# A change to a kernel

A Trainium2 kernel in Tile. Each change is traced through the code before it is run; then its result is given, and at the end why.

## The inputs

From the reference program:

~~~python
D_MODEL = 1024
BATCH = 1
SEQ = 1024
DEPTH = 2
GRID_W = 64
CTX_LEN = 256
HD = 64
D_A = D_MODEL // 2
D_B = D_MODEL - D_A
H_A = D_A // (2 * HD)
H_B = D_B // HD
QBLK = 128
WIN_R = 8
WIN_C = 16
ROPE_THETA = 10000.0
D_RNN = D_MODEL
N_RG_BLOCKS = 8
RG_BW = D_RNN // N_RG_BLOCKS
RG_C = 8.0
CONV_RNN = 4
D_FF = ((8 * D_MODEL // 3 + 127) // 128) * 128
CONV_FFN = 3
N_EVEN = (DEPTH + 1) // 2
N_ODD = DEPTH // 2
DEEPNORM_ALPHA = (2 * DEPTH) ** 0.25
DEEPNORM_BETA = (8 * DEPTH) ** -0.25
NORM_EPS = 1e-5
kernel_name = 'hybrid_diffattn_natten_rglru_dit'
_drawn_inputs = setup_inputs
def setup_inputs(seed: int = 0) -> dict:
    key = jax.random.key(seed)
    keys = list(jax.random.split(key, 40))
    f32 = jnp.float32
    def nrm(shape, scale):
        return jax.random.normal(keys.pop(), shape, f32) * scale
    u = jax.random.uniform(keys.pop(), (N_ODD, 2, D_RNN), f32, 0.81, 0.998)
    s = u ** (1.0 / RG_C)
    beta = DEEPNORM_BETA
    return {
        'x': nrm((BATCH, SEQ, D_MODEL), 1.0),
        'c': nrm((BATCH, D_MODEL), 1.0),
        'ctx': nrm((BATCH, CTX_LEN, D_MODEL), 1.0),
        'c_ctx': nrm((D_MODEL,), 1.0),
        'ada_w': nrm((DEPTH, D_MODEL, 6 * D_MODEL), 0.5 * D_MODEL ** -0.5),
        'ada_b': nrm((DEPTH, 6 * D_MODEL), 0.01),
        'ln1_g': 1.0 + nrm((DEPTH, D_MODEL), 0.02),
        'ln1_b': nrm((DEPTH, D_MODEL), 0.02),
        'ln2_g': 1.0 + nrm((DEPTH, D_MODEL), 0.02),
        'ln2_b': nrm((DEPTH, D_MODEL), 0.02),
        'ffn_w_up': nrm((DEPTH, D_MODEL, 2 * D_FF), D_MODEL ** -0.5),
        'ffn_conv_w': nrm((DEPTH, CONV_FFN, 2 * D_FF), CONV_FFN ** -0.5),
        'ffn_conv_b': nrm((DEPTH, 2 * D_FF), 0.01),
        'ffn_w_down': nrm((DEPTH, D_FF, D_MODEL), beta * D_FF ** -0.5),
        'att_w_in': nrm((N_EVEN, D_MODEL, 3 * (D_A + D_B)), D_MODEL ** -0.5),
        'att_w_out': nrm((N_EVEN, D_A + D_B, D_MODEL), beta * (D_A + D_B) ** -0.5),
        'diff_lq1': nrm((N_EVEN, HD), 0.1),
        'diff_lk1': nrm((N_EVEN, HD), 0.1),
        'diff_lq2': nrm((N_EVEN, HD), 0.1),
        'diff_lk2': nrm((N_EVEN, HD), 0.1),
        'diff_subln_g': 1.0 + nrm((N_EVEN, 2 * HD), 0.02),
        'na_rpb': nrm((N_EVEN, H_B, 2 * WIN_R - 1, 2 * WIN_C - 1), 0.02),
        'rnn_w_in': nrm((N_ODD, D_MODEL, 2 * D_RNN), D_MODEL ** -0.5),
        'rnn_conv_w': nrm((N_ODD, CONV_RNN, D_RNN), CONV_RNN ** -0.5),
        'rnn_conv_b': nrm((N_ODD, D_RNN), 0.01),
        'rg_a_param': jnp.log(s) - jnp.log1p(-s),
        'rg_wa': nrm((N_ODD, 2, N_RG_BLOCKS, RG_BW, RG_BW), RG_BW ** -0.5),
        'rg_ba': nrm((N_ODD, 2, N_RG_BLOCKS, RG_BW), 0.01),
        'rg_wx': nrm((N_ODD, 2, N_RG_BLOCKS, RG_BW, RG_BW), RG_BW ** -0.5),
        'rg_bx': nrm((N_ODD, 2, N_RG_BLOCKS, RG_BW), 0.01),
        'rnn_w_out': nrm((N_ODD, D_RNN, D_MODEL), beta * D_RNN ** -0.5),
    }
def setup_inputs(seed=0):
    import zlib
    import numpy as np
    out = dict(_drawn_inputs(seed))
    spreads = {}
    factors = {'ctx': 3.754,
     'ada_b': 5.01,
     'ffn_conv_b': 34.593,
     'diff_lq1': 8.0,
     'diff_lk1': 8.0,
     'diff_lq2': 8.0,
     'diff_lk2': 8.0,
     'diff_subln_g': 52.436,
     'na_rpb': 64.0,
     'rnn_conv_b': 8.0,
     'rg_ba': 64.0,
     'rg_bx': 64.0}
    for name, (base, spread) in spreads.items():
        noise = np.random.default_rng([zlib.crc32(name.encode()), seed]).standard_normal(out[name].shape)
        drawn = base * np.exp(spread * noise) if base else spread * noise
        out[name] = jnp.asarray(drawn.astype(out[name].dtype))
    for name, factor in factors.items():
        out[name] = (out[name] * factor).astype(out[name].dtype)
    return out
~~~

## The kernel

This version passes the check below. Parts that the changes do not touch are left out, as marked.

~~~python
import itertools
from functools import partial
from contextlib import ExitStack
import numpy as np
import concourse.bass as bass
import concourse.tile as tile
from concourse import mybir
F32 = mybir.dt.float32
F32R = mybir.dt.float32r
AF = mybir.ActivationFunctionType
ALU = mybir.AluOpType
AX = mybir.AxisListType
PSUM = bass.MemoryType.PSUM
DRAM = bass.MemoryType.DRAM
P = 128
D = 1024
KD = D // P
TL = 1024
TC = 256
T = TL + TC
NT = T // P
NTL = TL // P
GW = 64
DFF = 2816
KF = DFF // P
ALPHA = float(np.float32((2 * 2) ** 0.25))
EPS = 1e-5
LAM0 = 0.8 - 0.6
NEG = -1e30
CHUNKS = ((0, 512), (512, 512), (1024, 256))
LCHUNKS = CHUNKS[:2]
KEEP = 2
KEEP_LAST = 3
FINISH = "PPPPMMDD"
C_LN = 0
C_FC = C_LN + 64
C_RC = C_FC + 352
C_RG = C_RC + 40
C_END = C_RG + 48
class Kernel:
    def __init__(self, nc, tc, es, a):
# ... lines 42 to 47 left out
        self.ring = self.pool(es, "ring", 3)
        self.aring = None
        d = es.enter_context(tc.tile_pool(name="dram", bufs=1, space=DRAM))
        self.qk_s = [d.tile([P, T], F32, name=f"qk_s{i}", tag=f"qk_s{i}") for i in range(16)]
        self.v_s = d.tile([NT, P, D], F32, name="v_s", tag="v_s")
        self.att_s = d.tile([KD, P, T], F32, name="att_s", tag="att_s")
        self.g_s = d.tile([KF, P, T], F32, name="g_s", tag="g_s")
        self.x_s = [d.tile([NT, P, D], F32, name=f"x_s{i}", tag=f"x_s{i}") for i in range(3)]
        self.gate_s = d.tile([2, 2, KD, 2, P], F32, name="gate_s", tag="gate_s")
        self.r_s = d.tile([KD, P, TL], F32, name="r_s", tag="r_s")
    def pool(self, es, name, bufs, space=bass.MemoryType.SB, **kw):
        return es.enter_context(self.tc.tile_pool(name=name, bufs=bufs, space=space,
                                                  reuse_waits="tile", **kw))
    def ld(self, out, in_):
        i = self.nc.sync.dma_start(out=out, in_=in_)
        if self.ld_key:
            self.in_turn(self.ld_key, i)
    def st(self, out, in_):
        return self.nc.sync.dma_start(out=out, in_=in_)
    def in_turn(self, key, first, last=None):
        if key in self.turns:
            self.after(first, self.turns[key])
        self.turns[key] = last or first
    def after(self, ins, prev):
        self.tc.add_manual_dep(ins.ins, prev.ins.name, mybir.DependencyInfo(
            mybir.DependencyClass.NoSync, mybir.DependencyReason.DATA), reason="order")
    def split(self, raw, h, l, sub=None):
        self.cast = self.nc.scalar.copy(h, raw)
        (sub or self.nc.vector).tensor_sub(l, raw, h.bitcast(F32))
    def load_split(self, pool, src, shape, tag, rbufs, bufs, sub=None, cast=None):
        raw = pool.tile(shape, F32, name=tag + "r", tag=tag + "r", bufs=rbufs)
        h = pool.tile(shape, F32R, name=tag + "h", tag=tag + "q", bufs=bufs)
        l = pool.tile(shape, F32R, name=tag + "l", tag=tag + "q", bufs=bufs)
        self.ld(raw, src)
        if cast is None:
            self.split(raw, h, l, sub)
        else:
            cast.tensor_copy(h, raw)
            sub.tensor_sub(l, raw, h.bitcast(F32))
        return h, l
    def weight(self, src, shape=(P, KD, P), sub=None, cast=None):
        return self.load_split(self.ring, src, list(shape), "w", 3, 6, sub or self.nc.gpsimd, cast)
    def mm3(self, out, a, b, first=True, last=True, **kw):
        mm = self.nc.tensor.matmul
        i = mm(out, a[0], b[0], start=first, stop=False, **kw)
        mm(out, a[0], b[1], start=False, stop=False, **kw)
        j = mm(out, a[1], b[0], start=False, stop=last, **kw)
        if self.pe_key:
            self.in_turn(self.pe_key, i, j)
    def bcast_row(self, tile_, row):
        self.ld(tile_, row.to_broadcast([P, row.shape[-1]]))
    def setup(self):
        nc, c, a = self.nc, self.const, self.a
        craw = c.tile([P, KD, 2], F32, name="craw")
        self.ld(craw, a["cc"])
        cs = c.tile([P, KD, 2], F32, name="cs")
        nc.scalar.activation(cs, craw, AF.Silu)
        self.s4 = c.tile([P, KD, 4], F32R, name="s4")
        nc.scalar.copy(self.s4[:, :, 0:2], cs)
        nc.vector.tensor_sub(self.s4[:, :, 2:4], cs, self.s4[:, :, 0:2].bitcast(F32))
        self.sel = c.tile([5, 2], F32, name="sel")
        self.ld(self.sel, a["sel"])
        self.ident = c.tile([P, P], F32, name="ident")
        self.cv = c.tile([P, C_END], F32, name="cv")
        self.mhalf = c.tile([P, 1], F32, name="mhalf")
        nc.gpsimd.memset(self.mhalf, -0.5)
        self.modc = [c.tile([P, 6, KD, 2], F32, name=f"modc{l}") for l in range(2)]
        self.modA = [c.tile([P, KD, 2], F32, name=f"modA{i}") for i in range(3)]
        self.modB = [c.tile([P, KD, 2], F32, name=f"modB{i}") for i in range(3)]
    def setup2(self, tmp):
# ... lines 118 to 120 left out
        lq = tmp.tile([P, 4, 64], F32, name="lq")
        self.ld(lq, a["lqk"].unsqueeze(0).to_broadcast([P, 4, 64]))
        self.gv = c.tile([P, 1], F32, name="gv")
        self.ld(self.gv, a["subln"])
        nc.vector.tensor_scalar_mul(self.gv, self.gv, 1.0 - LAM0)
        lp = tmp.tile([P, 2, 64], F32, name="lp")
        ls = c.tile([P, 2], F32, name="ls")
        self.nlam = c.tile([P, 1], F32, name="nlam")
# ... lines 129 to 133 left out
    def lnv(self, l, which):
        return self.cv[:, C_LN + (l * 4 + which) * 8:C_LN + (l * 4 + which) * 8 + 8]
    def fold(self, i, l_ln, ln, l_mod, sh, sc, n=2):
        nc = self.nc
        g = self.lnv(l_ln, ln).unsqueeze(2).to_broadcast([P, KD, n])
        b = self.lnv(l_ln, ln + 1).unsqueeze(2).to_broadcast([P, KD, n])
        m = self.modc[l_mod]
        A, B = self.modA[i][:, :, :n], self.modB[i][:, :, :n]
        nc.vector.tensor_mul(A, m[:, sc, :, :n], g)
        nc.vector.tensor_mul(B, m[:, sc, :, :n], b)
        nc.vector.tensor_add(B, B, m[:, sh, :, :n])
    def ada(self, pool, jobs, b):
        nc = self.nc
        nr = max(2 if l == 0 or part < 2 else 1 for l, part in jobs)
        rows = pool.tile([P, nr, D], F32, name="c_rows")
        self.ld(rows, self.a["c_rows"][:nr].unsqueeze(0).to_broadcast([P, nr, D]))
        nc.scalar.activation(rows, rows, AF.Silu)
        bias = pool.tile([P, 2, 6, KD], F32, name="ada_b")
        self.ld(bias, self.a["ada_b"])
        for l, part in jobs:
            n = 2 if l == 0 or part < 2 else 1
            assert n <= nr
            sums = pool.tile([P, KD, 2], F32, name="sums", tag="sums", bufs=2)
            for k in range(KD):
                w = self.ring.tile([P, D], F32, name="wr", tag="wr")
# ... lines 159 to 168 left out
            if part in (2, 5):
                row = (pool.tile([KD, 2, P], F32, name="row", tag="row") if n == 2 else
                       self.ln.tile([P, 512], F32, name="m", tag="m", bufs=2)[:KD, :2 * P].rearrange(
# ... lines 172 to 178 left out
    def rows_to_channels(self, pool, ps, bias, dsts):
        nc = self.nc
        rows = pool.tile([5, 512], F32, name="ada_rows", tag="ada_rows", bufs=2)
# ... lines 182 to 196 left out
    def alloc_h(self, es, **kw):
        pool = self.pool(es, "h", 1, **kw)
        self.hh = pool.tile([P, KD, T], F32R, name="hh")
        self.hl = pool.tile([P, KD, T], F32R, name="hl")
    def alloc_q(self, es, ctx):
        pool = self.pool(es, "hq", 1, side="right")
        two = lambda name, w=(KD // 2, 512): tuple(pool.tile([P, *w], F32R, name=name + i) for i in "hl")
        self.q = {n: two(n) for n in ("b11", "b21", "b22")}
        self.hc = two("hc", (KD, TC)) if ctx else None
        self.es12 = ExitStack()
        p12 = self.pool(self.es12, "m12", 1, side="right")
        self.m12 = [p12.tile([P, 512], F32, name=f"m12{k}", tag=f"m12{k}") for k in range(KD // 2)]
    def modulate_q(self, ys, t0, fold):
# ... lines 210 to 212 left out
        A, B = self.modA[fold], self.modB[fold]
        for k in range(KD):
# ... lines 215 to 218 left out
            m = (self.m12[k][:, c0:c0 + n] if raw else
                 self.ln.tile([P, 512], F32, name="m", tag="m", bufs=2)[:, :n])
# ... lines 221 to 227 left out
    def sums(self, es):
# ... lines 229 to 233 left out
        tiles = {(n, k): pool.tile([P, 2, 512], F32R, name=n, tag=f"{n}{k}")
                 for n in ("t1", "t2", "t3", "t4") for k in K if n != "t4" or k < 2}
        pool_t = self.pool(es_t, "tq", 1)
        tmp = lambda: pool_t.tile([P, 512], F32, name="tq", tag="tq", bufs=2)
        def parts(n, k, t, sub):
            o = tiles[n, k]
            self.split(t, o[:, 0], o[:, 1], sub)
        def t2(k):
            t, (h, l) = tmp(), part("b11", k)
            nc.vector.tensor_add(t, self.m12[k], h)
            nc.vector.tensor_add(t, t, l)
            parts("t2", k, t, nc.vector)
            return t
        def t4(k, t):
            h, l = part("b21", k)
            nc.vector.tensor_sub(t, h, t)
            nc.vector.tensor_add(t, t, l)
            parts("t4", k, t, nc.gpsimd if k % 2 else nc.vector)
# ... lines 252 to 268 left out
        for k in (2, 3):
            tiles["t4", k] = pool.tile([P, 2, 512], F32R, name="t4", tag=f"t4{k}")
# ... lines 271 to 274 left out
    def block(self, out, w, c0, cn, more=()):
        more = iter(more)
        for k in range(KD):
            self.mm3(out, (w[0][:, k], w[1][:, k]),
                     (self.hh[:, k, c0:c0 + cn], self.hl[:, k, c0:c0 + cn]), k == 0, k == KD - 1)
            next(more, None)
    def qkv(self, esa):
        nc, a = self.nc, self.a
        with ExitStack() as es:
# ... lines 284 to 286 left out
            with ExitStack() as es1:
                vp = self.pool(es1, "vproj", 1)
                wv = []
                def w_v(half, k):
                    raw = self.ring.tile([P, 512], F32, name="wvr", tag="wr")
                    h = vp.tile([P, 512], F32R, name="wvh", tag=f"wvh{k}")
                    lo = vp.tile([P, 512], F32R, name="wvl", tag=f"wvl{k}")
                    self.ld(raw, a["w_v"][half, k])
                    self.split(raw, h, lo, nc.gpsimd)
                    wv.append((h, lo))
                def v_part(half, t, ps, ks):
                    sl = slice(t * P, (t + 1) * P)
                    for k in ks:
                        self.mm3(ps, (hh[:, k, sl], hl[:, k, sl]), wv[8 * half + k], k == 0,
                                 k == KD - 1)
                    if k == KD - 1:
                        v = vp.tile([P, 512], F32, name="v", tag="v", bufs=2)
                        nc.scalar.copy(v, ps)
                        self.st(self.v_s[t, :, half * 512:half * 512 + 512], v)
                self.ld_key, self.pe_key = "start", "start_pe"
                for q in range(4):
                    rows = self.banks(7)
                    for c in range(4):
                        raw = self.sets[0].tile([P, 2, 512], F32, name="ada_raw",
                                                tag=("kh0", "kh1", "kl0", "kl1", "v")[(4 * q + c) % 5])
                        w = [self.ring.tile([P, 2, 512], F32R, name="w" + i, tag="wq", bufs=6)
# ... lines 313 to 331 left out
                    for k in (2 * q, 2 * q + 1):
                        xr = self.sets[0].tile([P, T], F32, name="x_raw",
# ... lines 334 to 358 left out
            with ExitStack() as es1:
                qp = self.pool(es1, "qkproj", 1)
                more = self.ada(qp, [(0, p) for p in (2, 3, 4, 5)] + [(1, 0), (1, 1)], 0)
                cos = qp.tile([P, TL], F32, name="cos")
                sin = qp.tile([P, TL], F32, name="sin")
# ... lines 364 to 368 left out
                for n, i in enumerate((0, 4, 1, 5, 2, 6, 3, 7, 8, 12, 9, 13, 10, 14, 11, 15)):
# ... lines 370 to 379 left out
                    q = qp.tile([P, T], F32, name="q", tag="q")
# ... lines 381 to 387 left out
                    if i < 8:
                        rot = qp.tile([P, TL], F32, name="rot", tag="rot")
# ... lines 390 to 398 left out
    def heads(self, n, out, sub=None):
# ... lines 400 to 403 left out
        v = pool.tile([P, NT, P], F32, name="v", tag="v")
        out.append((parts, v))
        for m in range(2):
            rows = slice(m * 64, m * 64 + 64)
            qr = pool.tile([P, T], F32, name="qr", tag="qr")
            kr = pool.tile([P, T], F32, name="kr", tag="kr")
# ... lines 410 to 412 left out
            qs = pool.tile([P, T], F32R, name="qs", tag=f"qs{m}")
            kh = pool.tile([P, T], F32R, name="kh", tag=f"kh{m}")
            kl = pool.tile([P, T], F32R, name="kl", tag=f"kl{m}")
            parts.append((qs, kh, kl))
            yield
            self.dve(nc.vector.tensor_copy(qs, qr))
            self.pl(nc.gpsimd.tensor_sub(qs[64:128], qr[64:128], qs[64:128].bitcast(F32)))
            yield
            self.dve(nc.vector.tensor_copy(kh, kr))
            if sub is None:
                self.pl(nc.gpsimd.tensor_sub(kl, kr, kh.bitcast(F32)))
            else:
                sub.tensor_sub(kl, kr, kh.bitcast(F32))
        self.ld(v, self.v_s[:, :, n * P:(n + 1) * P].rearrange("t p e -> p t e"))
    def dve(self, ins):
        self.in_turn("att_dve", ins)
    def pl(self, ins):
        self.in_turn("att_pool", ins)
    def act(self, *args, **kw):
        self.in_turn("att_act", self.nc.scalar.activation(*args, **kw))
    def mm(self, *args, **kw):
        self.in_turn("att_pe", self.nc.tensor.matmul(*args, **kw))
    def turn(self, out, in_):
        self.in_turn("att_pe", self.nc.tensor.transpose(out, in_, self.ident))
    def room(self):
        self.rooms = self.rooms % 4 + 1
        i = self.rooms - 1
        return (self.pool_p if i < 2 else self.pool_a).tile([P, T], F32, name="p", tag=f"p{i % 2}")
    def scores(self, out, parts, tq, k0, n):
        qs, kh, kl = parts
        q = qs[:, tq:tq + P]
        self.mm(out, q, kh[:, k0:k0 + n], start=True, stop=False)
        self.mm(out, q, kl[:, k0:k0 + n], start=False, stop=True)
    def attention(self):
        with ExitStack() as es:
            self.pool_a = self.pool(es, "att", 1)
            d = self.diff
            n = NatAttention(self, d.heads)
            units = [(d, h, b) for h in range(4) for b in range(NTL + 1)]
            nd = len(units)
            units += [(n, h, j, m) for h in range(4) for j in range(NTL + 1) for m in range(2)
                      if j < NTL or m == 0]
            steps = [self.first] + [o.unit(*u) for o, *u in units[1:]]
            due = []
            def s(i, n=1):
                if 0 <= i < len(units):
                    for _ in range(n):
                        next(steps[i], None)
            def done(i):
                if 0 <= i < nd and units[i][2] == NTL:
                    due.append((i + (3 if i < nd - 1 else 6), units[i][0].finish(units[i][1])))
            def f(i, n=1):
                if due and due[0][0] <= i:
                    for _ in range(n):
                        if next(due[0][1], 0) == 0:
                            due.pop(0)
                            break
            for i in range(nd):
# ... lines 471 to 481 left out
                d.ahead(h, b)
                if h == 2 and b > 2 or h == 3 and b < 2:
                    next(n.first, None)
                s(0 if last else i + 1)
                s(i)
                s(i - 1)
                done(i - 1)
            for i in range(nd, len(units) + 2):
                s(i + 2)
                if i == nd:
# ... lines 492 to 494 left out
                if t >= nd:
                    s(t, 2)
                    f(i, 2)
                if i < len(units):
                    n.ahead(*units[i][1:])
                if i == nd:
                    s(nd - 1, 2)
                    done(nd - 1)
                elif t > nd:
                    s(t - 1, 2)
    def turn_out(self, o, blk, scale, bank):
        st = self.pool_a.tile([P, T], F32, name="st", tag="st", bufs=1)
        for g0 in range(0, NT, 4):
            gn = min(4, NT - g0)
            ot = self.banks(next(bank), w=gn * P)
            for i in range(gn):
                self.turn(ot[:, i * P:(i + 1) * P], o[:, g0 + i])
            yield
            self.act(st[:, g0 * P:(g0 + gn) * P], ot, AF.Copy, scale=scale)
            if g0 + 4 >= NT:
                self.st(self.att_s[blk], st)
            yield
    def gates(self, pool, l, which, n):
        out = []
        for s in range(n):
            g = pool.tile([P, D], F32, name=f"g{s}")
            src = self.gate_s[l, which, :, s].unsqueeze(0)
            self.ld(g.rearrange("p (k c) -> p k c", k=KD), src.to_broadcast([P, KD, P]))
            out.append(g)
        return out
    def ln_vecs(self, pool, l, which):
        out = []
        for i in range(2):
            t_ = pool.tile([P, D], F32, name=f"lnv{i}")
            self.bcast_row(t_, self.a["lnv"][l * 4 + which * 2 + i:l * 4 + which * 2 + i + 1])
            out.append(t_)
        return out
    def ln_tile(self, pool, y, x, last):
        nc = self.nc
        s4 = pool.tile([P, 4], F32, name="s4", tag="s4", bufs=4)
# ... lines 535 to 539 left out
        nc.gpsimd.tensor_tensor(rs, rs, self.mhalf, op=ALU.pow)
        if not last:
            nc.vector.tensor_mul(nm, nm, rs)
            nc.scalar.activation(y, y, AF.Identity, scale=rs, bias=nm)
        return nm, rs
    def modulate(self, ys, t0, fold):
        nc = self.nc
        s = 0 if t0 < NTL else 1
        n = len(ys) * P
        A, B = self.modA[fold], self.modB[fold]
        sl = slice(t0 * P, t0 * P + n)
        for k in range(KD):
            pt = self.bank()
            for i, y in enumerate(ys):
                nc.tensor.transpose(pt[:, i * P:(i + 1) * P], y[:, k * P:(k + 1) * P], self.ident)
            m = self.ln.tile([P, 512], F32, name="m", tag="m", bufs=2)
            nc.scalar.activation(m[:, :n], pt[:, :n], AF.Identity, scale=A[:, k, s:s + 1],
                                 bias=B[:, k, s:s + 1])
            nc.vector.tensor_copy(self.hh[:, k, sl], m[:, :n])
            nc.vector.tensor_sub(self.hl[:, k, sl], m[:, :n], self.hh[:, k, sl].bitcast(F32))
            yield
    def spare(self, which):
        which = itertools.cycle(which)
        self.bank = lambda: self.banks(next(which))
    def banks(self, i, n=1, w=None):
        return self.pb[:, i * 512:i * 512 + (w or n * 512)]
    def proj_ln(self, src, w, nk, l, which, nt, x_in, x_out, nx, fold, sizes, more=(), held={},
# ... lines 567 to 569 left out
        with ExitStack() as es:
# ... lines 571 to 576 left out
            for size in sizes:
# ... lines 578 to 586 left out
                for k in range(nk):
# ... lines 588 to 600 left out
                    else:
                        hl = (self.sets[0].tile([P, T], F32R, name="a", tag=("qs0", "kh0", "kl0")[k % 3])
                              if first else
                              self.aring.tile([P, T], F32R, name="a", tag=f"a{next(self.aslot)}"))
# ... lines 605 to 607 left out
                    else:
                        ar = (self.sets[0].tile([P, 512], F32, name="ar", tag=("qr", "kr", "v")[k % 3])
                              if first else
                              self.aring.tile([P, 512], F32, name="ar", tag="ar", bufs=3))
# ... lines 612 to 640 left out
                def norm(t):
                    x = pool.tile([P, D], F32, name="x", tag="x", bufs=3)
                    self.ld(x, x_in[t])
                    sums[t] = self.ln_tile(pool, ys[t], x, last(t))
                def rows(t):
# ... lines 646 to 665 left out
                    xn = pool.tile([P, D], F32, name="xn", tag="xn", bufs=2)
# ... lines 667 to 669 left out
                for (t, half), o in zip(group, acc):
                    hs = slice(half * 512, half * 512 + 512)
                    if half == 0:
                        ys[t] = self.ln.tile([P, T], F32, name="y", tag=f"y{t % 5}")[:, :D]
# ... lines 674 to 701 left out
            def rest():
                for f in late:
                    f()
                es_rows.close()
# ... lines 706 to 709 left out
    def chain(self, left):
        while left:
            for _ in left[0]:
                yield
            left.pop(0)
    def conv(self, c, u, cvw):
        nc, n = self.nc, u.shape[-1]
        nc.scalar.activation(c, u, AF.Identity, scale=cvw[:, 1:2], bias=cvw[:, 3:4])
        nc.vector.scalar_tensor_tensor(c[:, 1:], u[:, :n - 1], cvw[:, 0:1], c[:, 1:],
                                       op0=ALU.mult, op1=ALU.add)
        nc.vector.scalar_tensor_tensor(c[:, :n - 1], u[:, 1:], cvw[:, 2:3], c[:, :n - 1],
                                       op0=ALU.mult, op1=ALU.add)
    def quarters(self, j, l, order):
        nc, half = self.nc, KD // 2
        have = {}
        def load(part):
            r = self.ring.tile([P, KD, P], F32, name="wr", tag="wr")
            self.ld(r, self.a["w_up"][l, part * KF + j])
            have[f"a{part + 1}1"], have[f"a{part + 1}2"] = r[:, :half], r[:, half:]
# ... lines 729 to 732 left out
        def parts(x, sub):
            i = next(self.wslot)
            w = (self.ring.tile([P, 2, half, P], F32R, name="wq", tag="wq", bufs=6) if i < 6 else
                 self.aring.tile([P, T], F32R, name="aq", tag=f"a{i - 6}")[:, :D].rearrange(
                     "p (i k c) -> p i k c", i=2, k=half))
            self.split(x, w[:, 0], w[:, 1], sub)
            return w
        def tmp():
            return self.aring.tile([P, 512], F32, name="sq", tag="ar", bufs=3).rearrange(
                "p (k c) -> p k c", k=half)
# ... lines 743 to 745 left out
        def get(n):
            if n not in have and n[0] == "a":
                load(1)
            if n not in have:
                x, y, op = made[n]
                x, y = get(x), get(y)
                have[n] = tmp()
                op(have[n], x, y)
            return have[n]
        for n in order:
            yield n, parts(get(n), dve if n[0] == "a" else pl)
    SEVEN = {"p1": ("a11", "b11"), "p2": ("a12", "b21"), "p6": ("s2", "t2"), "p5": ("s1", "t1"),
             "p7": ("s3", "t3"), "p3": ("s4", "b22"), "p4": ("a22", "t4")}
    AHEAD = 4
    def ffn_up(self, l, nt, left, rows, lanes, jobs=()):
# ... lines 761 to 767 left out
        seq = early + [(j, "p3") for j in soon] + [(j, i) for j in range(2) for i in cg]
# ... lines 769 to 774 left out
        with ExitStack() as es:
# ... lines 776 to 794 left out
            def lane(i):
                return self.ln.tile([P, T], F32, name="lane", tag=f"y{lanes[i]}")
            def copy(ps):
                t_ = self.ln.tile([P, 512], F32, name="m", tag="m", bufs=2)
                nc.scalar.copy(t_, ps)
                return t_
            def chan(j, part):
                at = C_FC + (l * 44 + part * KF + j) * 4
                return self.cv[:, at:at + 4]
            def gate(j):
                if not ctx or j < 2:
                    c[j, 0] = lane(3)
                if ctx and j < 2:
                    self.conv(c[j, 0][:, TL:], self.banks(6 + j % 2)[:, :TC], chan(j, 0))
                self.conv(c[j, 0][:, :TL], u[j, 0][:, :TL], chan(j, 0))
                nc.scalar.activation(c[j, 0][:, :n], c[j, 0][:, :n], AF.Gelu_apprx_tanh)
            def finish(j, i):
                A, B, C = (self.banks(3 * (j % 2) + b) for b in range(3))
                X = self.banks(6 + j % 2)
                if i == "p1":
                    small[j, 1] = copy(A)
                elif i == "p2":
                    u[j, 0] = lane(j % 2)
                    nc.vector.tensor_add(u[j, 0][:, :512], B, small.pop((j, 1)))
                elif i == "cg":
                    if j > 1:
                        c[j, 0] = lane(3)
                        self.conv(c[j, 0][:, TL:], X[:, :TC], chan(j, 0))
                elif i == "p6":
                    small[j, 2] = copy(A)
                    if j in soon:
                        t_ = small.pop((j, 2))
                        nc.vector.tensor_add(t_, B, t_)
                        nc.vector.tensor_add(u[j, 0][:, 512:TL], C, t_)
                        gate(j)
                elif i == "p5":
                    small[j, 5] = copy(B if j in soon else C)
                elif i == "p7":
                    u[j, 1] = lane(2)
                    nc.vector.tensor_add(u[j, 1][:, 512:TL], A, small.pop((j, 5)))
                elif i == "p3":
                    if j not in soon:
                        nc.vector.tensor_add(u[j, 0][:, 512:TL], C, small.pop((j, 2)))
                        gate(j)
                elif i == "p4":
                    nc.scalar.copy(u[j, 1][:, :512], A)
                    c[j, 1] = lane(4)
                    self.conv(c[j, 1][:, :TL], u[j, 1][:, :TL], chan(j, 1))
                elif i == "cv":
                    self.conv(c[j, 1][:, TL:], X[:, TC:], chan(j, 1))
                if i == end:
                    g = u.pop((j, 0))
                    nc.vector.tensor_mul(g[:, :n], c.pop((j, 0))[:, :n], c.pop((j, 1))[:, :n])
                    u.pop((j, 1))
                    self.st(self.g_s[j, :, :n], g[:, :n])
                    del made[j], making[j]
            for at, (j, i) in enumerate(seq):
                for jj, ii in seq[at:at + self.AHEAD]:
                    make(jj, wants(ii))
                A, B, C = (self.banks(3 * (j % 2) + b) for b in range(3))
                X = self.banks(6 + j % 2)
# ... lines 856 to 889 left out
    def rnn(self, left):
# ... lines 891 to 895 left out
        t16 = lambda n: pool.tile([P, 16], F32, name=n)
# ... lines 897 to 913 left out
        big = lambda tag, bufs=1, w=T, dt=F32: pool.tile([P, w], dt, name=tag, tag=tag, bufs=bufs)
        px, py, pg = self.banks(0, w=T), self.banks(3, w=TL), self.banks(5, w=T)
        act = nc.scalar.activation
        def turn(*args, **kw):
            self.in_turn("rnn", act(*args, **kw))
        def lane(i, n):
            j = {0: 0, 1: 1, 4: 2}.get(i)
            if j is not None and n % 2:
                return self.aring.tile([P, T], F32, name="lane", tag=f"a{j}")
            return self.ln.tile([P, T], F32, name="lane", tag=f"y{i}")
        def dve(ins):
            self.in_turn("rnn_dve", ins)
        def gelu(n):
            yg = lane(4, n)[:, :TL]
            turn(yg, py, AF.Gelu_apprx_tanh)
            return yg
# ... lines 930 to 977 left out
        def between(more, half, end):
            for k in range(KD):
                if k == KD // 2 - 1 and half or k == KD - 1 and end:
                    next(more)
                yield
        more = iter(())
        held = {}
        self.pe_key = "rnn_pe"
        for n in range(KD):
# ... lines 987 to 1019 left out
            raw = self.aring.tile([P, 512], F32, name="ar", tag="ar", bufs=3)
            g = [pool.tile([P, 4, P], F32R, name=f"wg{i}", tag=f"wg{i}") for i in range(2)]
# ... lines 1022 to 1025 left out
        def rest():
            with es:
                yield from more
        return rest(), held
    def run(self):
# ... lines 1031 to 1033 left out
        self.pb = self.pool(esa, "banks", 1, PSUM).tile([P, 8 * 512], F32, name="pb")
# ... lines 1035 to 1047 left out
        def begun():
            es0.close()
            self.alloc_q(esh, True)
        left, rest = self.proj_ln(self.att_s, a["w_ao"], KD, 0, 0, NT, a["x"], self.x_s[0], NT, 0, (5, 5, 5, 5),
                            begun=begun, early=True, quarters=True)
        self.ffn_up(0, NT, left, rest, (0, 1, 2, 3, 4), [(1, p) for p in range(2, 6)])
# ... lines 1054 to 1060 left out
        more, held = self.rnn(left)
        def begun():
            es1.close()
            self.alloc_q(esh, False)
# ... lines 1065 to 1070 left out
class DiffAttention:
    def __init__(self, kn):
        self.kn = kn
        self.heads, self.outs = [], {}
        for _ in kn.heads(0, self.heads, kn.nc.vector):
            pass
        self.next = iter(())
    def ahead(self, h, b):
        kn = self.kn
        if b == 1:
            self.next = kn.heads(h + 1, self.heads)
            next(self.next)
        elif 1 < b < NTL:
            next(self.next, None)
    def unit(self, h, b):
        kn, nc = self.kn, self.kn.nc
        parts, v = self.heads[h]
        nt, n, nk, k0 = (1, T, NT, 0) if b < NTL else (2, TC, 2, NTL)
        small = lambda name, w: kn.pool_p.tile([P, w], F32, name=name, tag=name, bufs=4)
        nm, ss, rr, cf = small("nm", 4), small("ss", 4), small("rr", 4), small("cf", 2)
# ... lines 1091 to 1103 left out
        for m in range(2):
            p.append(kn.room()[:, :n * nt])
            for t in range(nt):
                j, sl = m * nt + t, slice(t * n, (t + 1) * n)
                kn.act(p[m][:, sl], ps[m][:, sl], AF.Exp, bias=nm[:, j:j + 1],
                       accum_out=ss[:, j:j + 1])
            if m == 1:
                kn.dve(nc.vector.reciprocal(rr[:, :2 * nt], ss[:, :2 * nt]))
                kn.dve(nc.vector.scalar_tensor_tensor(
                    cf[:, :nt], ss[:, :nt], kn.nlam, rr[:, nt:2 * nt], op0=ALU.mult, op1=ALU.mult))
            yield
        for c0, c1 in ((0, 512), (512, T)) if b < NTL else ((0, TC), (TC, 2 * TC)):
            t = c0 // n
            kn.dve(nc.vector.scalar_tensor_tensor(p[0][:, c0:c1], p[1][:, c0:c1], cf[:, t:t + 1],
                                                  p[0][:, c0:c1], op0=ALU.mult, op1=ALU.add))
            yield
        pool = kn.pool_a
        wT = pool.tile([P, T], F32, name="wT", tag="wT", bufs=2)
        def turn(g):
            pt = kn.banks((6, 7, 6)[g])
            w = min(4, nt * nk - 4 * g)
            for j in range(w):
                kn.turn(pt[:, j * P:(j + 1) * P], p[0][:, (4 * g + j) * P:(4 * g + j + 1) * P])
            return wT[:, 4 * g * P:(4 * g + w) * P], pt[:, :w * P]
        kn.act(*turn(0), AF.Copy)
        yield
        if b < NTL:
            for g in [turn(1), turn(2)]:
                kn.act(*g, AF.Copy)
        yield
        if b == 0:
            self.outs[h] = pool.tile([P, NT, P], F32, name="o", tag="o", bufs=2)
        o = self.outs[h]
        rs = pool.tile([P, 2], F32, name="rs", tag="rs", bufs=2)
        po = [kn.banks(7)[:, t * P:(t + 1) * P] for t in range(nt)]
        for t in range(nt):
            for j in range(nk):
                kn.mm(po[t], wT[:, (t * nk + j) * P:(t * nk + j + 1) * P], v[:, k0 + j],
                      start=j == 0, stop=j == nk - 1)
        for t in range(nt):
            kn.dve(nc.vector.tensor_scalar_mul(o[:, b + t], po[t], rr[:, t:t + 1]))
        yield
        for t in range(nt):
            sq = pool.tile([P, P], F32, name="sq", tag="sq", bufs=2)
            kn.act(sq, o[:, b + t], AF.Square, accum_out=rs[:, t:t + 1])
        pl, r = nc.gpsimd, rs[:, :nt]
        kn.pl(pl.tensor_scalar(r, r, 1.0 / P, EPS, op0=ALU.mult, op1=ALU.add))
        kn.pl(pl.tensor_tensor(r, r, kn.mhalf.to_broadcast([P, nt]), op=ALU.pow))
        for t in range(nt):
            kn.pl(pl.tensor_scalar_mul(o[:, b + t], o[:, b + t], rs[:, t:t + 1]))
    def finish(self, h):
        return self.kn.turn_out(self.outs[h], h, self.kn.gv, itertools.repeat(6))
class NatAttention:
    plan = "hthhtttthht"
    def __init__(self, kn, heads):
        self.kn, self.pool = kn, kn.pool_a
        self.cm = self.pool.tile([P, GW], F32, name="cm")
        kn.ld(self.cm, kn.a["colmask"])
        self.heads, self.bias, self.outs = heads, {}, {}
        self.slot, self.pair = 0, 4
        self.first = self.tables(0)
    def tables(self, pr):
        nc = self.kn.nc
        bt, bi = self.bias[pr] = [], []
        for m in range(2):
            b_ = self.pool.tile([P, 15, GW], F32, name="bt", tag=f"bt{m}", bufs=2)
            self.kn.ld(b_, self.kn.a["rpb"][2 * pr + m])
            bt.append(b_)
            yield
            pl = self.kn.pl
            pl(nc.gpsimd.tensor_add(b_, b_, self.cm.unsqueeze(1).to_broadcast([P, 15, GW])))
            yield
            i_ = self.pool.tile([P, 9, GW], F32, name="bi", tag=f"bi{m}", bufs=2)
            bi.append(i_)
            pl(nc.gpsimd.tensor_copy(i_, b_[:, 3:12]))
            pl(nc.gpsimd.tensor_scalar_add(i_[0:64, 8], i_[0:64, 8], NEG))
            pl(nc.gpsimd.tensor_scalar_add(i_[64:128, 0], i_[64:128, 0], NEG))
            yield
    def ahead(self, pr, j, m):
        if pr < 3 and (j, m) == (1, 0):
            self.next = {"h": self.kn.heads(5 + pr, self.heads), "t": self.tables(pr + 1)}
        i = 2 * j + m - 2
        if pr < 3 and 0 <= i < len(self.plan):
            next(self.next[self.plan[i]], None)
    @staticmethod
    def window(j):
        return (2 * j - 4, 9, 192) if 2 <= j <= 5 else (0 if j < 2 else 8, 8, 0)
    def unit(self, pr, j, m):
        kn, nc, pool = self.kn, self.kn.nc, self.pool
        parts, v = self.heads[4 + pr]
        bt, bi = self.bias[pr]
        ps = kn.banks(self.slot, 2)
        self.slot = 2 - self.slot
        nu = 4 if j == NTL else 1
        nm, ss, rr = (kn.pool_p.tile([P, 4], F32, name=s, tag=s, bufs=4)[:, :nu] for s in ("nm", "ss", "rr"))
        r0, nr, c0 = self.window(j)
        if j < NTL:
            cut = 512 - c0
            kn.scores(ps[:, c0:512], parts[m], j * P, r0 * GW, cut)
            if nr == 9:
                kn.scores(ps[:, 512:768], parts[m], j * P, r0 * GW + cut, 256)
            c1 = c0 + nr * GW
            kn.scores(ps[:, c1:c1 + TC], parts[m], j * P, TL, TC)
            b_ = bi[m] if nr == 9 else bt[m][:, r0 - 2 * j + 7:r0 - 2 * j + 7 + nr]
            mx = kn.pool_p.tile([P, 2], F32, name="mx", tag="mx", bufs=4)
            kn.dve(nc.vector.tensor_reduce(mx[:, 0:1], ps[:, c1:c1 + TC], axis=AX.X, op=ALU.max))
            kn.dve(nc.vector.tensor_tensor_reduce(
                ps[:, c0:c1], ps[:, c0:c1], b_.rearrange("p a c -> p (a c)"), 1.0, mx[:, 0:1],
                ALU.add, ALU.max, mx[:, 1:2]))
            kn.dve(nc.vector.tensor_scalar_mul(nm, mx[:, 1:2], -1.0))
            ps = ps[:, c0:c1 + TC]
        else:
            for u in range(4):
                kn.scores(ps[:, u * TC:(u + 1) * TC], parts[u % 2], TL + u // 2 * P, TL, TC)
            kn.dve(nc.vector.tensor_reduce(nm, ps.rearrange("p (u k) -> p u k", u=nu), axis=AX.X,
                                           op=ALU.max, negate=True))
        n = ps.shape[1]
        yield
        p = kn.room()
        for u in range(nu):
            sl = slice(u * n // nu, (u + 1) * n // nu)
            kn.act(p[:, sl], ps[:, sl], AF.Exp, bias=nm[:, u:u + 1], accum_out=ss[:, u:u + 1])
        kn.dve(nc.vector.reciprocal(rr, ss))
        for u in range(nu):
            sl = slice(u * n // nu, (u + 1) * n // nu)
            kn.dve(nc.vector.tensor_scalar_mul(p[:, sl], p[:, sl], rr[:, u:u + 1]))
        yield
        pT = pool.tile([P, T], F32, name="wT", tag="wT", bufs=2)
        self.pair = 10 - self.pair
        ba, bb = kn.banks(self.pair), kn.banks(self.pair + 1)
        work = ((ba, 0, 4, 0), (bb, 4, 4 if j == NTL else 2, 4 * P if j == NTL else nr * GW))
        for pt, g0, gn, c0 in work:
            for g in range(gn):
                kn.turn(pt[:, g * P:(g + 1) * P], p[:, c0 + g * P:c0 + (g + 1) * P])
        if j < NTL and nr == 9:
            kn.turn(bb[:64, 2 * P:3 * P], p[:, 8 * GW:9 * GW])
        yield
        for pt, g0, gn, c0 in work:
            kn.act(pT[:, g0 * P:(g0 + gn) * P], pt[:, :gn * P], AF.Copy)
        if j < NTL and nr == 9:
            kn.dve(nc.vector.tensor_copy(pT[:64, 6 * P:7 * P], bb[:64, 2 * P:3 * P]))
        yield
        if pr not in self.outs:
            self.outs[pr] = pool.tile([P, T], F32, name="o", tag="o", bufs=2)
        o = self.outs[pr]
        if j == NTL:
            for u in range(4):
                hs, qs = slice(u % 2 * 64, u % 2 * 64 + 64), slice(u // 2 * P, u // 2 * P + P)
                for k in range(2):
                    kn.mm(ba[hs, qs], v[:, NTL + k, hs], pT[:, (2 * u + k) * P:(2 * u + k + 1) * P],
                          start=k == 0, stop=k == 1)
            yield
            kn.act(o[:, TL:], ba[:, :TC], AF.Copy)
            kn.st(kn.att_s[4 + pr], o)
            return
        seq = [(k, P, r0 // 2 + k) for k in range(4)] + [(4 + k, P, NTL + k) for k in range(2)]
        if nr == 9:
            seq.append((6, 64, r0 // 2 + 4))
        hs = slice(m * 64, m * 64 + 64)
        po = bb[hs, 3 * P:]
        for k, (s, n, tb) in enumerate(seq):
            kn.mm(po, v[:n, tb, hs], pT[:n, s * P:(s + 1) * P], start=k == 0, stop=k == len(seq) - 1)
        yield
        kn.act(o[hs, j * P:(j + 1) * P], po, AF.Copy)
def _blocks(w, n):
    k, c = w.shape
    return np.ascontiguousarray(w.reshape(k // P, P, c // n, n).transpose(2, 1, 0, 3))
def _chan(v):
    v = v.reshape(-1, v.shape[-1] // P, P)
    return v.reshape(-1, P).T
def _layout(inp):
# ... lines 1275 to 1277 left out
    x = np.concatenate([lat, ctx], 0)
    o["x"] = np.ascontiguousarray(x.reshape(NT, P, D))
    o["xT"] = np.ascontiguousarray(x.T.reshape(KD, P, T).transpose(1, 0, 2))
    cc = np.stack([f["c"][0], f["c_ctx"]], -1)
# ... lines 1282 to 1314 left out
    o["subln"] = np.ascontiguousarray(f["diff_subln_g"].reshape(P, 1))
    cq, ck = np.arange(GW)[:, None], np.arange(GW)[None]
    rel = np.clip(ck - cq + 15, 0, 30)
    low = f["na_rpb"][0][:, :, rel].transpose(0, 2, 1, 3)
    up = low[:, :, np.maximum(np.arange(15) - 1, 0)]
    o["rpb"] = np.ascontiguousarray(np.concatenate([low, up], 1))
    c0 = np.clip(np.arange(GW) - 8, 0, GW - 16)[:, None]
    cm = np.where((ck >= c0) & (ck < c0 + 16), 0.0, NEG).astype(np.float32)
    o["colmask"] = np.ascontiguousarray(np.concatenate([cm, cm], 0))
# ... lines 1324 to 1334 left out
    o["cos"] = np.ascontiguousarray(np.tile(np.cos(ang), (2, 1)))
    o["sin"] = np.ascontiguousarray(np.tile(np.sin(ang) * sign, (2, 1)))
    return o
def kernel(**inputs):
# ... lines 1339 to 1343 left out
    a = {n: nc.dram_tensor(n, v.shape, mybir.dt.from_np(v.dtype), kind="ExternalInput").ap()
         for n, v in arrays.items()}
    out = nc.dram_tensor("out", (NTL, P, D), F32, kind="ExternalOutput").ap()
# ... lines 1347 to 1353 left out
~~~

## The check

Each version is built for the chip and then run in the instruction-level simulator with its race detector on. The run must end, and the outputs must be finite and agree with the reference within bounds. A version can fail by a data race, a semaphore race, a deadlock, NaN or inf, wrong values, a read of memory that it has not written, or a refusal by the build. The simulator fills memory that was never written with NaN and refuses most reads of bytes that still belong to an earlier tile. Tile gives a tile its slot at its first write; tiles of one tag take their slots in the order in which the code first writes them, while other ready work may be reordered; a deadlock over slots is found when the kernel is built.

## Change 1, to the kernel above

~~~diff
--- before.py
+++ after.py
@@ -453,7 +453,7 @@
             units += [(n, h, j, m) for h in range(4) for j in range(NTL + 1) for m in range(2)
                       if j < NTL or m == 0]
             steps = [self.first] + [o.unit(*u) for o, *u in units[1:]]
-            due = []
+            due = n.before = []
             def s(i, n=1):
                 if 0 <= i < len(units):
                     for _ in range(n):
@@ -502,6 +502,7 @@
                     done(nd - 1)
                 elif t > nd:
                     s(t - 1, 2)
+            n.finish()
     def turn_out(self, o, blk, scale, bank):
         st = self.pool_a.tile([P, T], F32, name="st", tag="st", bufs=1)
         for g0 in range(0, NT, 4):
@@ -1161,6 +1162,7 @@
         kn.ld(self.cm, kn.a["colmask"])
         self.heads, self.bias, self.outs = heads, {}, {}
         self.slot, self.pair = 0, 4
+        self.due, self.unit_no, self.st = [], 0, None
         self.first = self.tables(0)
     def tables(self, pr):
         nc = self.kn.nc
@@ -1224,9 +1226,6 @@
             sl = slice(u * n // nu, (u + 1) * n // nu)
             kn.act(p[:, sl], ps[:, sl], AF.Exp, bias=nm[:, u:u + 1], accum_out=ss[:, u:u + 1])
         kn.dve(nc.vector.reciprocal(rr, ss))
-        for u in range(nu):
-            sl = slice(u * n // nu, (u + 1) * n // nu)
-            kn.dve(nc.vector.tensor_scalar_mul(p[:, sl], p[:, sl], rr[:, u:u + 1]))
         yield
         pT = pool.tile([P, T], F32, name="wT", tag="wT", bufs=2)
         self.pair = 10 - self.pair
@@ -1237,34 +1236,57 @@
                 kn.turn(pt[:, g * P:(g + 1) * P], p[:, c0 + g * P:c0 + (g + 1) * P])
         if j < NTL and nr == 9:
             kn.turn(bb[:64, 2 * P:3 * P], p[:, 8 * GW:9 * GW])
+        out = self.turned(bb, self.unit_no) if j < NTL else None
+        self.unit_no += 1
         yield
         for pt, g0, gn, c0 in work:
             kn.act(pT[:, g0 * P:(g0 + gn) * P], pt[:, :gn * P], AF.Copy)
+        if out:
+            out()
         if j < NTL and nr == 9:
             kn.dve(nc.vector.tensor_copy(pT[:64, 6 * P:7 * P], bb[:64, 2 * P:3 * P]))
         yield
         if pr not in self.outs:
-            self.outs[pr] = pool.tile([P, T], F32, name="o", tag="o", bufs=2)
+            self.outs[pr] = pool.tile([P, NT, P], F32, name="o", tag="o", bufs=2)
         o = self.outs[pr]
         if j == NTL:
             for u in range(4):
-                hs, qs = slice(u % 2 * 64, u % 2 * 64 + 64), slice(u // 2 * P, u // 2 * P + P)
                 for k in range(2):
-                    kn.mm(ba[hs, qs], v[:, NTL + k, hs], pT[:, (2 * u + k) * P:(2 * u + k + 1) * P],
-                          start=k == 0, stop=k == 1)
+                    kn.mm(ba[:, u * GW:(u + 1) * GW], pT[:, (2 * u + k) * P:(2 * u + k + 1) * P],
+                          v[:, NTL + k, u % 2 * GW:(u % 2 + 1) * GW], start=k == 0, stop=k == 1)
             yield
-            kn.act(o[:, TL:], ba[:, :TC], AF.Copy)
-            kn.st(kn.att_s[4 + pr], o)
+            for u in range(4):
+                kn.act(o[:, NTL + u // 2, u % 2 * GW:(u % 2 + 1) * GW], ba[:, u * GW:(u + 1) * GW],
+                       AF.Copy, scale=rr[:, u:u + 1])
+            self.due += [(self.unit_no, pr, t) for t in range(NTL, NT)]
             return
         seq = [(k, P, r0 // 2 + k) for k in range(4)] + [(4 + k, P, NTL + k) for k in range(2)]
         if nr == 9:
             seq.append((6, 64, r0 // 2 + 4))
-        hs = slice(m * 64, m * 64 + 64)
-        po = bb[hs, 3 * P:]
+        hs = slice(m * GW, m * GW + GW)
+        po = ba[:, :GW]
         for k, (s, n, tb) in enumerate(seq):
-            kn.mm(po, v[:n, tb, hs], pT[:n, s * P:(s + 1) * P], start=k == 0, stop=k == len(seq) - 1)
+            kn.mm(po, pT[:n, s * P:(s + 1) * P], v[:n, tb, hs], start=k == 0, stop=k == len(seq) - 1)
         yield
-        kn.act(o[hs, j * P:(j + 1) * P], po, AF.Copy)
+        kn.act(o[:, j, hs], po, AF.Copy, scale=rr)
+        if m == 1:
+            self.due.append((self.unit_no, pr, j))
+    def turned(self, bank, now):
+        if self.before or not self.due or self.due[0][0] > now:
+            return None
+        kn, (_, pr, t) = self.kn, self.due.pop(0)
+        kn.turn(bank[:, 3 * P:], self.outs[pr][:, t])
+        if t == 0:
+            self.st = self.pool.tile([P, T], F32, name="st", tag="st", bufs=1)
+        def move():
+            kn.act(self.st[:, t * P:(t + 1) * P], bank[:, 3 * P:], AF.Copy)
+            if t == NT - 1:
+                kn.st(kn.att_s[4 + pr], self.st)
+        return move
+    def finish(self):
+        bank = itertools.cycle((6, 7))
+        while self.due:
+            self.turned(self.kn.banks(next(bank)), self.unit_no)()
 def _blocks(w, n):
     k, c = w.shape
     return np.ascontiguousarray(w.reshape(k // P, P, c // n, n).transpose(2, 1, 0, 3))
~~~

### Trace

1. The diff, hunk by hunk.
- `attention`: `due = n.before = []` gives the NatAttention object the list of pending `turn_out` generators. `n.finish()` is added after the loop.
- `__init__`: new `self.due, self.unit_no, self.st`.
- `unit`, second stage: the DVE loop scaling `p` by `rr` is removed.
- `unit`, third stage: `turned(bb, self.unit_no)` transposes a finished block into `bb[:, 3P:]`. The fourth stage calls `out()`.
- Outputs: `o` becomes `[P, NT, P]`, tag "o". The matmul operands are swapped, `po` moves from `bb[hs, 3P:]` to `ba[:, :GW]`, and `rr` becomes the scale of the evacuating ACT instruction.
- `turned`/`finish`: tag "st" (bufs=1), banks `bb`, then 6 and 7 at the end, and the DRAM store of `att_s[4 + pr]`.

2. Is `self.before` bound, and the same list, when read? It is assigned before any `s(...)` runs a Nat unit. `due.append` and `due.pop(0)` mutate it without rebinding. The parameters called `n` in `s` and `f` are local to those functions. Closed by `due = n.before = []`.

3. Is the swapped product right? `pT[:n, s*P:(s+1)*P]` is [keys, 128 queries] and `v[:n, tb, hs]` is [keys, 64]. The Trainium skill's TensorE page gives `lhsT.T @ rhs`, so `po` is [128 queries, 64 channels], which matches `ba[:, :GW]`. Both operands are F32 and start at partition 0. The short ninth-row block has K=64 on both sides, and its `pT` slot 6 is filled by the DVE copy. The 64 fp32 columns fit in one bank. The shapes close.

4. Does normalisation commute? Query is now the partition of `po`, and `rr` is [P, 1] per query for `nu = 1`. Scaling after the sum therefore equals scaling `p` before it. Exponentials are at most 1 after the max bias, so nothing overflows. The operand is legal: `turn_out` already passes a [P, 1] AP as `scale` to an `AF.Copy`.
   For `j == NTL`, u = 0..3 has query tile `u // 2` and head `u % 2`. Scores use `parts[u % 2]` at `TL + u // 2 * P`. The product uses `pT` blocks 2u and 2u+1 with `v` columns `u % 2 * GW`, and the output goes to `o[:, NTL + u // 2, u % 2 * GW:...]` with `rr[:, u:u + 1]`. For u = 3 that is blocks 6 and 7, tile 9, the second head. The indices agree.

5. Do the accumulation groups interfere? On the NTL unit four groups share bank `ba`. Each runs k = 0, 1 to its end before the next starts. A later start clears written bits but not data, and no earlier group continues. On other units one group of six or seven matmuls runs in `ba` alone. Its first matmul has start=True, so stale bits from the transposes do not matter.

6. Does `po` in `ba` destroy transposes still needed? Stage three writes `ba` columns 0..511, stage four copies them to `pT`, stage five writes `ba[:, :64]`, stage six reads it. All are views of one tile, `pb`, so Tile orders the write after the read. The next unit uses the other pair because `self.pair = 10 - self.pair` alternates 6/7 and 4/5.
   Diff head 3's `turn_out` uses bank 6 through `f(i, 2)`. Each such call issues its transposes and then its ACT read. `f` runs after `s(t, 2)` and before `s(t - 1, 2)`.

7. Which stages does `s(t, 2)` cover? A Nat unit needs six resumptions. The printed loop gives one, two and two; the sixth lies in left-out lines before `s(t, 2)`, since the store ending the old NTL unit was reached in passing code. The natural reading is that `s(t, 2)` covers stages three and four together, and `s(t - 1, 2)` five and six. Bank 6 then holds nothing live across `f`.

8. Can `move` see a replaced `self.st`? It reads `self.st` at stage four, and a second `turned` with t = 0 in between would misdirect block 9. Under step 7, no unit intervenes between the two resumptions. Also, each `move` captures its own `pr` and `t`. In `finish`, `turned(...)()` calls the mover at once.

9. Is each block complete when transposed? `due` receives (unit, pr, j) only after the m = 1 ACT write, and the m = 0 unit finished before it. NTL appends t = 8 and 9 last. Pops are first-in first-out, so per pr they run 0..9. The test `self.due[0][0] > now` never blocks, since `unit_no` only grows, but code order already puts the write first and Tile waits on it.
   Counting: diff head 3's finish is due at nd + 5 and, with two resumptions per trip, is popped at nd + 8. About three Nat blocks are waiting by then. Units with j < NTL drain one each, while blocks arrive about one per two units, so the queue empties. Pair 0's blocks 8 and 9 go out during pair 1's first units; pair 3's last ones go to `finish`, with `before` long empty, so no `None()` call arises.

10. Slots of tag "st", one buffer: can the owners cycle? Diff's generator is popped only after its store is issued, and `turned` returns None until then. For pr + 1, t = 0 follows t = 9 of pr with its store. Each first write depends only on earlier instructions. All ten 128-column pieces are written before the DMA, so no unwritten bytes go out.

11. Tag "o", two slots: pr 2's first write needs pr 0's last transpose, issued early in pr 1. Pr 1 needs diff head 3's tile, finished near nd + 8, well before unit nd + 17. Size is unchanged: NT·P·4 = T·4 = 5120 bytes per partition.

12. `rr` now lives until stage six: are four slots enough? The reciprocal writes it at stage two. By the loop, a unit's stage six comes about two or three trips later, so the release of the unit four back precedes the write. Diff units already keep `rr` to their output scaling. The exact trip depends on the unseen line, but a margin remains at either position.

13. The added transpose in `bb[:, 3P:]`: for j < NTL the other content ends at 3P (blocks 0, 1 and the 64-partition block at 2P). NTL fills all of `bb` and skips `turned`. ACT and DVE reads and PE writes of this bank are within one tensor, which Tile serialises. `finish` uses banks 6 and 7 under the same tracking.

14. Removed loop: no hand-written wait went with it. The transposes now depend on the ACT Exp writes, and `p` is still fully written by them. The store into `att_s[4 + pr]` has [channel, token] layout after the transpose, as before.

15. Weighing: no fault was found. The riskiest new access is the write through `self.st` in `move`, closed by `s(t, 2)` running turn and move together; next is `rr` held over four slots. Both lean a little on a left-out schedule line. The forecast is that the version passes.

Verdict before the run: it passes the check (chance of passing: 84 in 100).

### Result

The version passed the check. It also gave the right result on a Trainium2 chip.

## Why change 1 passed

A near version deadlocked:

~~~text
DeadlockException: Deadlock detected!
Tile bt_5635 (needed by I-5636, InstDMACopy from kernel.py::62) is waiting for a slot of tag 'bt0' of pool 'att' (bufs=2); all of that tag's slots are held by bt_4007, bt_4994.
Tile bt_5832 (needed by I-5833, InstDMACopy from kernel.py::62) is waiting for a slot of tag 'bt1' of pool 'att' (bufs=2); all of that tag's slots are held by bt_4194, bt_5206.
Tile wh_7436 (needed by I-7439, InstTensorCopy from kernel.py::75) is waiting for a slot of tag 'wq' of pool 'ring' (bufs=6); all of that tag's slots are held by wh_7358, wh_7384, wh_7410, wl_7359, wl_7385, wl_7411.
[cut]
~~~

From that version to this one:

~~~diff
--- before.py
+++ after.py
@@ -454,5 +454,5 @@
                       if j < NTL or m == 0]
             steps = [self.first] + [o.unit(*u) for o, *u in units[1:]]
-            due = []
+            due = n.before = []
             def s(i, n=1):
                 if 0 <= i < len(units):
@@ -1273,5 +1273,5 @@
             self.due.append((self.unit_no, pr, j))
     def turned(self, bank, now):
-        if not self.due or self.due[0][0] > now:
+        if self.before or not self.due or self.due[0][0] > now:
             return None
         kn, (_, pr, t) = self.kn, self.due.pop(0)
~~~

The weak place is tag "st" of the attention pool, with bufs=1 and two users: `turn_out` for diff head 3, and `turned`. Every write of either tile goes through `kn.act`, which chains all of them in code order by "att_act".

Head 3's finish starts at nd + 5. Its six yields take three trips at two resumptions each, so its store is issued at nd + 7 and the seventh resumption pops it at nd + 8. Without a gate, Nat transposes would fall among those trips. Whichever "st" is written first holds the only slot and still needs later ACT writes. The other tile's first write waits for that slot, yet stands before those writes in the chain, so neither can go on.

`if self.before or not self.due` returns None while that generator is pending, and `due = n.before = []` makes it the same list. Each owner then writes its whole tile and stores it before the next owner's first write.

The near version lacked exactly these two pieces and deadlocked at build. Its printed message does not name "st". The waiting 'bt0' and 'bt1' tiles, with both older pairs' slots held, are likely a consequence of Nat units stuck early; 'wq' is likely further downstream. The rule comes from the code and from the settled slot behaviour of Tile.

The trace in hindsight. The forecast was right. Step 10 decided it: it asked whether owners of the single "st" slot can cycle and closed that with the gate in `turned`, though it did not name the "att_act" chain that would make an interleaving fatal.



The recount agrees: six yields in `turn_out`, due at nd + 5, popped at nd + 8, six resumptions per Nat unit, ten pieces per Nat "st" (head 3 fills its own in three ACT writes).

Steps 7, 8 and 12 rested on the left-out schedule line, and step 9's "About three Nat blocks" did too. The pass settles that four `rr` slots suffice and that turn and move hold together as built; the stated chip result agrees on the values.

To carry over. When a change adds a second user of a one-slot tag whose writes are pinned in code order by a manual chain, check that one user's last write and store are issued before the other's first write, and find the line that enforces it.
